# A change to a kernel

A Trainium2 kernel in raw Bass. Each change is traced through the code before it is run; then its result is given, and at the end why.

## The inputs

From the reference program:

~~~python
D_MODEL = 2048
BATCH = 1
SEQ = 512
DEPTH = 2
CHUNK = 64
Q_BLOCK = 128
PLE_DIM = 256
HEAD_DIM = 128
N_HEADS_FOX = D_MODEL // HEAD_DIM
EXPAND = 128
N_HEADS_HG = D_MODEL // EXPAND
HG_V_DIM = D_MODEL // N_HEADS_HG
EPS = 1e-6
NEG = -1e30
kernel_name = "fox_hgrn2_interleaved_sandwich_ple"
_drawn_inputs = setup_inputs
def setup_inputs(seed: int = 0) -> dict:
    key = jax.random.key(seed)
    ks = jax.random.split(key, 16)
    D, H = D_MODEL, N_HEADS_FOX
    n_fox = (DEPTH + 1) // 2
    n_hg = DEPTH // 2
    nrm = lambda k, shape, fan: jax.random.normal(k, shape, jnp.float32) * fan ** -0.5
    gain = lambda k, shape: 1.0 + 0.05 * jax.random.normal(k, shape, jnp.float32)
    return {
        "x": jax.random.normal(ks[0], (BATCH, SEQ, D), jnp.float32),
        "p": jax.random.normal(ks[1], (DEPTH, BATCH, SEQ, PLE_DIM), jnp.float32),
        "w_in_fox": nrm(ks[2], (n_fox, D, 4 * D + H), D),
        "b_f_fox": jax.random.uniform(ks[3], (n_fox, H), jnp.float32, 1.0, 4.0),
        "g_q_fox": gain(ks[4], (n_fox, HEAD_DIM)),
        "g_k_fox": gain(ks[5], (n_fox, HEAD_DIM)),
        "w_out_fox": nrm(ks[6], (n_fox, D, D), D),
        "w_in_hg": nrm(ks[7], (n_hg, D, 4 * D), D),
        "lb_logits": 0.1 * jax.random.normal(ks[8], (DEPTH, D), jnp.float32),
        "g_o_hg": gain(ks[9], (n_hg, HG_V_DIM)),
        "w_out_hg": nrm(ks[10], (n_hg, D, D), D),
        "pre_norm": gain(ks[11], (DEPTH, D)),
        "post_norm": gain(ks[12], (DEPTH, D)),
        "w_pe": nrm(ks[13], (DEPTH, PLE_DIM, D), PLE_DIM),
        "w_pg": nrm(ks[14], (DEPTH, D, D), D),
    }
def setup_inputs(seed=0):
    import zlib
    import numpy as np
    out = dict(_drawn_inputs(seed))
    spreads = {}
    factors = {'lb_logits': 8.0}
    for name, (base, spread) in spreads.items():
        noise = np.random.default_rng([zlib.crc32(name.encode()), seed]).standard_normal(out[name].shape)
        drawn = base * np.exp(spread * noise) if base else spread * noise
        out[name] = __import__('jax').numpy.asarray(drawn.astype(out[name].dtype))
    for name, factor in factors.items():
        out[name] = (out[name] * factor).astype(out[name].dtype)
    return out
~~~

## The kernel

This version passes the check below. Parts that the changes do not touch are left out, as marked.

~~~python
from contextlib import ExitStack
import concourse.bass as bass
from concourse import mybir
F32 = mybir.dt.float32
F32R = mybir.dt.float32r
U8 = mybir.dt.uint8
ALU = mybir.AluOpType
ACT = mybir.ActivationFunctionType
AX = mybir.AxisListType
P = 128
S = 512
D = 2048
KT = D // P
TB = S // P
H = D // P
PLE = 256
PK = PLE // P
EPS = 1e-6
NEG = -1e30
LEVELS = 7
UB = 8
UPT = KT // UB
PE_UNITS = PK * KT // UB
RAW, RING = 2, 4
NORM_LAG = 3
HI_AHEAD, LO_AHEAD = 3, 2
U_PE = 0
U_F = U_PE + 2 * PE_UNITS
U_FOX = U_F + UPT
U_OUT = [U_FOX + 4 * UPT * H, 0]
U_PG = [U_OUT[0] + UPT * KT, 0]
U_HG = U_PG[0] + UPT * KT
U_OUT[1] = U_HG + 4 * UPT * H
U_PG[1] = U_OUT[1] + UPT * KT
U_END = U_PG[1] + UPT * KT
T_PE = 0
T_F = T_PE + 2 * KT
T_FOX = T_F + 1
T_OUT = [T_FOX + 4 * H, 0]
T_PG = [T_OUT[0] + KT, 0]
T_HG = T_PG[0] + KT
T_OUT[1] = T_HG + 4 * H
T_PG[1] = T_OUT[1] + KT
N_HG = T_FOX + 4 * H
FOX_FILL = {0: [(0, 0, 8)], 1: [(1, 0, 4)], 3: [(1, 4, 8)], 4: [(2, 0, 7)], 5: [(3, 0, 2)], 6: [(3, 2, 5)],
            7: [(3, 5, 7)]}
HG_FILL = {0: [(0, 0, 3)], 1: [(0, 3, 6)], 2: [(0, 6, 8)], 3: [(1, 0, 3)], 4: [(1, 3, 6)], 5: [(1, 6, 8)],
           6: [(2, 0, 3)], 7: [(2, 3, 6)], 8: [(2, 6, 7), (3, 0, 1)], 9: [(3, 1, 4)], 10: [(3, 4, 6)], 12: [(3, 6, 7)]}
FOX_HI = {0: (0, 2, []), 1: (2, 8, [3]), 2: (8, 15, []), 3: (0, 0, [4]), 5: (0, 0, [5])}
FOX_LO = {0: (0, 2, []), 1: (2, 6, []), 2: (6, 9, []), 3: (9, 11, [2]), 4: (11, 15, [3]), 6: (0, 0, [4]),
          7: (0, 0, [5])}
HG_HI = {0: (0, 6, []), 1: (6, 10, [3]), 2: (10, 15, []), 3: (0, 0, [4]), 5: (0, 0, [5])}
HG_LO = {0: (0, 6, []), 1: (6, 8, [2]), 2: (8, 11, [3]), 3: (11, 15, []), 4: (0, 0, [4]), 5: (0, 0, [5])}
G_PRE, G_POST, G_LB, G_Q, G_K, G_O, G_ROWS = 0, 2 * KT, 4 * KT, 6 * KT, 6 * KT + 1, 6 * KT + 2, 6 * KT + 3
def trunk(nc, x, p, w_in_fox, b_f_fox, g_q_fox, g_k_fox, w_out_fox, w_in_hg, lb_logits, g_o_hg,
          w_out_hg, pre_norm, post_norm, w_pe, w_pg, c_ident, c_causal, c_levels, out):
    pe_scr = nc.dram_tensor("pe_scr", (2 * KT, P, S), F32, kind="Internal").ap()
    c_scr = nc.dram_tensor("c_scr", (H, S), F32, kind="Internal").ap()
    def rows_of(w):
        return w.rearrange("(k p) n -> p k n", p=P)
# ... lines 61 to 66 left out
    with ctx:
        def sb(name, shape, dt=F32):
            return ctx.enter_context(nc.sbuf_tensor(name, shape, dt))
        def sem(name):
            return ctx.enter_context(nc.semaphore(name))
        ctx.enter_context(nc.allow_non_contiguous_dma(reason="one column of forget biases"))
        hT = sb("hT", [P, KT, S])
        xhi = sb("xhi", [P, KT, S], F32R)
        xlo = sb("xlo", [P, KT, S], F32R)
        yT = sb("yT", [P, KT, S])
# ... lines 77 to 81 left out
        ones = sb("ones", [P, P])
        causal = sb("causal", [P, P])
        levels = sb("levels", [P, LEVELS, S // 2], U8)
        gcol = sb("gcol", [P, P])
# ... lines 86 to 91 left out
        def wk(i, n=1):
            return work[:, i * S:(i + n) * S]
# ... lines 94 to 99 left out
        sq2, acc = [wk(5), wk(6)], wk(13)
        tg2, pe2, hout2, ostage2 = [wk(0), wk(1)], [wk(2), wk(3)], [wk(7), wk(8)], [wk(9), wk(10)]
# ... lines 102 to 107 left out
        FR = slice(P - 32, P)
        bank = [ctx.enter_context(nc.psum_tensor(f"bank{i}", [P, S], F32)) for i in range(8)]
        w_loaded = [sem(f"w_loaded{i}") for i in range(RAW)]
        hi_done, lo_done, w_used = sem("hi_done"), sem("lo_done"), sem("w_used")
        embed_done, tile_out = sem("embed_done"), sem("tile_out")
        xhi_done, x_ready = sem("xhi_done"), sem("x_ready")
        acc_zero, sq_done, acc_step = sem("acc_zero"), sem("sq_done"), sem("acc_step")
        norm_done, norm_rms, norm_ready = sem("norm_done"), sem("norm_rms"), sem("norm_ready")
        y_ready, yo_ready, yn_ready, hn_ready = sem("y_ready"), sem("yo_ready"), sem("yn_ready"), sem("hn_ready")
        tg_ready, h_new = sem("tg_ready"), sem("h_new")
# ... lines 118 to 143 left out
        def wait(eng, s, value):
            if not (isinstance(value, int) and value <= 0):
                eng.wait_ge(s, value)
        def end_of(k):
            return 2 * UPT - 1 if isinstance(k, int) and k == 0 else UPT * k + UPT
        def loop(eng, first, last, body):
            with eng.Fori(first, last) as i:
                body(i)
# ... lines 152 to 154 left out
            def load(u, i, per, src, k=UB):
                n = u + per * i
                if not isinstance(n, int) or n >= RAW:
                    sp.wait_ge(lo_done, n - RAW + 1)
                dst = raw[:, u % RAW, :].rearrange("p (k n) -> p k n", k=k)
                sp.dma_start(dst, src).then_inc(w_loaded[u % RAW], 16)
            def tile_units(u, i, per, w, col):
                for j in range(UPT):
                    load(u + j, i, per, w[:, UB * j:UB * (j + 1), bass.ds(col, P)])
# ... lines 164 to 175 left out
            def fox_head(n):
                for j in range(4):
                    tile_units(U_FOX + UPT * j, n - 1, 4 * UPT, wf, n * P + (j * D - P))
            def hg_head(n):
                for j, part in enumerate((2, 1, 0, 3)):
                    tile_units(U_HG + UPT * j, n - 1, 4 * UPT, wh, n * P + (part * D - P))
            def square(u, w):
                def pair(i):
                    for j in range(2):
                        tile_units(u + UPT * j, i, 2 * UPT, w, (2 * i + j) * P)
                for m in range(2 * UPT):
                    half, j = m // 2, m % 2
                    load(u + m, 0, 0, w[:, UB * half:UB * (half + 1), j * P:(j + 1) * P])
                loop(sp, 2, KT // 2 + 1, lambda i: pair(i - 1))
# ... lines 190 to 196 left out
        def _(pool):
# ... lines 198 to 200 left out
            def load_x(k, slot):
                if not (isinstance(k, int) and k < 4):
                    pool.wait_ge(x_turned, k - 3)
                pool.dma_start(xstage[slot].rearrange("p (t n) -> p t n", t=TB),
                               x_tok[:, :, bass.ds(k * P, P)]).then_inc(x_in[slot], 16)
# ... lines 206 to 211 left out
            def embed_unit(i, j, loads=True):
                if loads:
                    for m in range(2):
                        load_x(4 * i + 2 * j + m + 4, 2 * j + m)
                for f in range(4):
                    pool.wait_ge(tile_out, 8 * i + 4 * j + f + 1)
                    pool.dma_start(pe_scr[8 * i + 4 * j + f], pe_tile[f]).then_inc(pe_stored[f], 16)
# ... lines 219 to 224 left out
            def decay_row(g):
                if not isinstance(g, int):
                    pool.wait_ge(negm_ready, TB * g)
                pool.dma_start(ckb, c_scr[bass.ds(g, 1), :].to_broadcast([P, S])).then_inc(ck_in, 16)
                pool.wait_ge(ck_in, 16 * g + 16)
                pool.tensor_tensor(ckm.rearrange("p (t n) -> p t n", t=TB),
                                   ckb.rearrange("p (t n) -> p t n", t=TB),
                                   causal[:, :].unsqueeze(1).to_broadcast([P, TB, P]),
                                   ALU.subtract).then_inc(ckm_ready, 1)
            pool.wait_ge(const_in, 32)
            pool.wait_ge(f_ln, 2)
            pool.wait_ge(cq_ready, 1)
            decay_row(0)
            loop(pool, 1, H, decay_row)
            for lay in range(2):
                def add_h(k, lay=lay):
                    pool.wait_ge(yn_ready, KT * lay + k + 1)
                    pool.tensor_tensor(hT[:, k], hT[:, k], yT[:, k], ALU.add).then_inc(hn_ready, 1)
                loop(pool, 0, KT, add_h)
                def load_pe(i, lay=lay):
                    for j in range(2):
                        if not isinstance(i, int):
                            pool.wait_ge(h_new, KT * lay + 2 * i + j - 1)
                        pool.dma_start(pe2[j], pe_scr[KT * lay + 2 * i + j]).then_inc(pe_in[j], 16)
                def store_out(i):
                    for j in range(2):
                        pool.wait_ge(out_staged, 2 * i + j + 1)
                        pool.dma_start(out_tok[:, :, bass.ds((2 * i + j) * P, P)],
                                       ostage2[j].rearrange("p (t n) -> p t n", t=TB)).then_inc(out_stored[j], 16)
# ... lines 254 to 260 left out
                    def turn(i):
                        load_pe(i)
                        store_out(i - 1)
# ... lines 264 to 268 left out
        def _(act):
            def split(u, i=0, per=0):
                n = u + per * i
                if isinstance(n, int) and n >= U_END:
                    return
                act.wait_ge(w_loaded[u % RAW], 16 * (u // RAW + 1) + (16 * per // RAW) * i)
                wait(act, w_used, n - RING + 1)
                act.activation(whi[:, u % RING].rearrange("p k n -> p (k n)"), raw[:, u % RAW, :],
                               ACT.Copy).then_inc(hi_done, 1)
            def split_x(src, scale_at=None, ready=None, base=0):
                def one(k):
                    if ready is not None:
                        act.wait_ge(ready, base + k + 1)
                    scale = 1.0 if scale_at is None else gcol[:, bass.ds(scale_at + k, 1)]
                    act.activation(xhi[:, k], src[:, k], ACT.Copy, scale=scale).then_inc(xhi_done, 1)
                loop(act, 0, KT, one)
            def split_y(lay, k):
                act.wait_ge(y_ready, KT * lay + k + 1)
                act.activation(xhi[:, k], yT[:, k], ACT.Copy).then_inc(xhi_done, 1)
            def token_rms(stage):
                act.wait_ge(norm_done, stage + 1)
                act.activation(rinv[:, :], bank[7][:, :], ACT.Sqrt, bias=eps_c, scale=1.0 / D).then_inc(norm_rms, 1)
            act.wait_ge(g_turned, 1)
            act.activation(gcol[:, 0:G_ROWS], bank[7][:, 0:G_ROWS], ACT.Copy).then_inc(g_ready, 1)
            for n in range(2 * PK):
                act.wait_ge(pt_p, n + 1)
                act.activation(xhi[:, KT - 2 * PK + n], bank[2 + n][:, :], ACT.Copy).then_inc(phi_done, 1)
            for u in range(HI_AHEAD):
                split(u)
            act.wait_ge(p_ready, 2 * PK)
            def take_x(k, slot):
                act.wait_ge(x_turned, k + 1)
                act.activation(hT[:, k], bank[2 + slot][:, :], ACT.Copy).then_inc(h_ready, 1)
                wait(act, acc_step, k - 1)
                act.activation(sq2[slot], bank[2 + slot][:, :], ACT.Square).then_inc(sq_done, 1)
            def split_h(k):
                act.wait_ge(h_ready, k + 1)
                act.activation(xhi[:, k], hT[:, k], ACT.Copy,
                               scale=gcol[:, G_PRE + k:G_PRE + k + 1]).then_inc(xhi_done, 1)
            act.wait_ge(lb_sem, 2)
            act.activation(lbc[:, 0:2], lbc[:, 0:2], ACT.Exp).then_inc(lb_exp, 1)
            for u in range(2 * PE_UNITS):
                split(U_PE + u + HI_AHEAD)
                for slot in range(2):
                    take_x(2 * u + slot, slot)
                split_h(u)
            for k in range(2 * PE_UNITS, KT):
                if k == KT - 2 * PK:
                    act.wait_ge(w_used, U_F)
                split_h(k)
            split(U_F + HI_AHEAD)
            token_rms(0)
            split(U_F + 1 + HI_AHEAD)
            act.wait_ge(f_pre, 1)
            act.activation(fa[FR, :], fl[FR, :], ACT.Abs).then_inc(f_exp, 1)
            act.wait_ge(f_exp, 1)
            act.activation(fa[FR, :], fa[FR, :], ACT.Exp, scale=-1.0).then_inc(f_exp, 1)
            act.wait_ge(f_exp, 2)
            act.activation(fa[FR, :], fa[FR, :], ACT.Ln, bias=one_c[FR, :]).then_inc(f_ln, 1)
            def fox_head(h, proj=True, attn=True, first=False, fill=None):
                g = h - 1
                for u in range(4 * UPT):
# ... lines 331 to 334 left out
                    if first and u == 4:
                        act.wait_ge(f_turned, 1)
                        act.activation(cq[:, :, :], bank[6][:, 0:TB * 32].rearrange("p (t n) -> p t n", t=TB),
                                       ACT.Copy).then_inc(cq_ready, 1)
                        for n in range(4):
                            act.wait_ge(pe_stored[n], 16 * (KT // 2))
# ... lines 341 to 368 left out
            def hg_head(h, proj=True, attn=True, first=False, fill=None):
                g = h - 1
                for u in range(4 * UPT):
# ... lines 372 to 392 left out
                    if attn and u == 6:
                        act.wait_ge(ostat_done, g + 1)
                        act.activation(osq, bank[7][:, :], ACT.Sqrt, bias=eps_c, scale=1.0 / P).then_inc(orms_ready, 1)
                    if proj and u == 7:
                        act.wait_ge(tile_out, N_HG + 4 * h + 3)
                        act.activation(tq_t, q_t, ACT.Tanh).then_inc(tq_ready, 1)
            for lay, head in enumerate((fox_head, hg_head)):
                head(0, attn=False, first=True)
                loop(act, 1, H, head)
                def fill(u, lay=lay):
                    first, last, units = (FOX_HI, HG_HI)[lay].get(u, (0, 0, []))
                    for k in range(first, last):
                        split_y(lay, k)
                    for m in units:
                        split(U_OUT[lay] + m)
                act.wait_ge(w_used, U_OUT[lay])
                head(H, proj=False, fill=fill)
                split_y(lay, KT - 1)
                split(U_OUT[lay] + 2 * UPT + 2)
                def out_pair(i, lay=lay):
                    for j in range(2):
                        if not isinstance(i, int):
                            for m in range(UPT):
                                split(U_OUT[lay] + UPT * j + m + HI_AHEAD, i, 2 * UPT)
                        k = 2 * i + j
                        act.wait_ge(yo_ready, KT * lay + k + 1)
                        if not isinstance(i, int):
                            act.wait_ge(acc_step, KT * (2 * lay + 1) + k - 1)
                        act.activation(sq2[j], yT[:, k], ACT.Square).then_inc(sq_done, 1)
                out_pair(0)
                loop(act, 1, KT // 2, out_pair)
                split(U_PG[lay] + HI_AHEAD)
                token_rms(2 * lay + 1)
                split_x(hT, ready=hn_ready, base=KT * lay)
                for m in range(HI_AHEAD + 1, HI_AHEAD + 2 * UPT):
                    split(U_PG[lay] + m)
                def gate_pair(i, lay=lay):
                    for j in range(2):
                        k = 2 * i + j
                        if not (isinstance(i, int) and i == 0):
                            for m in range(UPT):
                                split(U_PG[lay] + UPT * j + m + HI_AHEAD, i, 2 * UPT)
                        act.wait_ge(w_used, U_PG[lay] + end_of(k))
                        if not isinstance(i, int):
                            act.wait_ge(h_new, KT * lay + k - 1)
                        act.activation(tg2[j], bank[T_PG[lay] % 2 ^ j][:, :], ACT.Tanh, scale=0.5).then_inc(tg_ready, 1)
                        if lay == 0:
                            act.wait_ge(h_new, k + 1)
                            if not isinstance(i, int):
                                act.wait_ge(acc_step, 2 * KT + k - 1)
                            act.activation(sq2[j], hT[:, k], ACT.Square).then_inc(sq_done, 1)
                        elif not (isinstance(k, int) and k == 0):
                            stage_out(k - 1, 1 - j)
                def stage_out(k, slot):
                    act.wait_ge(outT_done, k + 1)
                    if not isinstance(k, int):
                        if slot == 0:
                            act.wait_ge(out_stored[0], 8 * k)
                        else:
                            act.wait_ge(out_stored[1], 8 * k - 8)
                    elif k >= 2:
                        act.wait_ge(out_stored[slot], 16 * (k // 2))
                    act.activation(ostage2[slot], bank[2 + slot][:, :], ACT.Copy).then_inc(out_staged, 1)
                gate_pair(0)
                if lay == 0:
                    loop(act, 1, KT // 2, gate_pair)
                    act.wait_ge(w_used, U_HG)
                    split_x(hT, scale_at=G_PRE + KT)
                else:
                    gate_pair(1)
                    loop(act, 2, KT // 2 - 1, gate_pair)
                    gate_pair(KT // 2 - 1)
                    stage_out(KT - 1, 1)
        @block.vector
        def _(dve):
            steps = {"fixed": 0, "turn": None}
            def link(ins):
                ins.then_inc(v_step, 1)
                steps["fixed"] += 1
                turn = steps["turn"]
                dve.wait_ge(v_step, steps["fixed"] if turn is None else steps["fixed"] + turn)
            def linked_loop(first, last, links, body):
                start = steps["fixed"]
                with dve.Fori(first, last) as i:
                    steps["turn"] = links * (i - first)
                    body(i)
                    steps["turn"] = None
                assert steps["fixed"] == start + links, steps["fixed"] - start
                steps["fixed"] = start + links * (last - first)
            def split(u, i=0, per=0):
                n = u + per * i
                if isinstance(n, int) and n >= U_END:
                    return
                dve.wait_ge(hi_done, n + 1)
                wait(dve, w_used, n - RING + 1)
                dve.tensor_tensor(wlo[:, u % RING].rearrange("p k n -> p (k n)"), raw[:, u % RAW, :],
                                  whi[:, u % RING].rearrange("p k n -> p (k n)").bitcast(F32),
                                  ALU.subtract).then_inc(lo_done, 1)
            def split_one(stage, src, k):
                dve.wait_ge(xhi_done, KT * stage + k + 1)
                dve.tensor_tensor(xlo[:, k], src[:, k], xhi[:, k].bitcast(F32), ALU.subtract).then_inc(x_ready, 1)
            def split_scaled(stage, scale_at):
                def one(k):
                    dve.wait_ge(xhi_done, KT * stage + k + 1)
                    dve.scalar_tensor_tensor(xlo[:, k], hT[:, k], gcol[:, bass.ds(scale_at + k, 1)],
                                             xhi[:, k].bitcast(F32), ALU.mult, ALU.subtract).then_inc(x_ready, 1)
                loop(dve, 0, KT, one)
            def zero_acc():
                link(dve.memset(acc, 0.0))
            def add_square(k, stage, slot):
                dve.wait_ge(sq_done, KT * stage + k + 1)
                wait(dve, acc_step, KT * stage + k)
                dve.tensor_tensor(acc, acc, sq2[slot], ALU.add).then_inc(acc_step, 1)
            def token_rinv(stage):
                dve.wait_ge(norm_rms, stage + 1)
                dve.reciprocal(rinv[:, :], rinv[:, :]).then_inc(norm_ready, 1)
                dve.wait_ge(norm_ready, stage + 1)
            def take_tile(t0, used, dst, halve=False):
                dve.wait_ge(w_used, used)
                src = bank[t0 % 2][:, :]
                if halve:
                    dve.scalar_tensor_tensor(dst, src, 0.5, rinv[:, :], ALU.mult, ALU.mult).then_inc(tile_out, 1)
                else:
                    dve.tensor_tensor(dst, src, rinv[:, :], ALU.mult).then_inc(tile_out, 1)
            dve.memset(small[:, 2:3], 0.0)
            dve.memset(ones[:, :], 1.0).then_inc(const_set, 1)
            dve.memset(eps_c, EPS)
            dve.memset(one_c, 1.0)
            dve.memset(acc, 0.0)
            link(dve.memset(small[:, 3:4], 0.0))
            for n in range(2 * PK):
                dve.wait_ge(phi_done, n + 1)
                dve.tensor_tensor(xlo[:, KT - 2 * PK + n], bank[2 + n][:, :],
                                  xhi[:, KT - 2 * PK + n].bitcast(F32), ALU.subtract).then_inc(p_ready, 1)
            for u in range(LO_AHEAD):
                split(u)
# ... lines 529 to 542 left out
            lower, upper = lbc[:, 4], lbc[:, 5]
            def split_h(k):
                dve.wait_ge(xhi_done, k + 1)
                dve.scalar_tensor_tensor(xlo[:, k], hT[:, k], gcol[:, G_PRE + k:G_PRE + k + 1],
                                         xhi[:, k].bitcast(F32), ALU.mult, ALU.subtract).then_inc(x_ready, 1)
            for u in range(2 * PE_UNITS):
                split(U_PE + u + LO_AHEAD)
                for f in range(4):
                    if f < 3:
                        dve.wait_ge(embed_done, 3 * u + f + 1)
                    else:
                        dve.wait_ge(w_used, u + 1)
                    wait(dve, pe_stored[f], 16 * u)
                    dve.tensor_copy(pe_tile[f], bank[embed_banks[f]][:, :]).then_inc(tile_out, 1)
                    if f == 1 and u:
                        add_square(2 * u - 1, 0, 1)
                    if f == 3:
                        add_square(2 * u, 0, 0)
                split_h(u)
            add_square(KT - 1, 0, 1)
            for k in range(2 * PE_UNITS, KT):
                split_h(k)
            split(U_F + LO_AHEAD)
            token_rinv(0)
            split(U_F + 1 + LO_AHEAD)
            dve.wait_ge(const_in, 32)
# ... lines 569 to 573 left out
            link(dve.memset(fone, 1.0))
            dve.wait_ge(w_used, U_F + UPT)
            dve.tensor_tensor(fl[FR, :], bank[T_F % 2][FR, :], rinv[FR, :], ALU.mult).then_inc(tile_out, 1)
            dve.wait_ge(tile_out, T_F + 1)
            dve.wait_ge(bias_in, 16)
            dve.tensor_scalar(fl[FR, :], fl[FR, :], bf_c[FR, :], None, ALU.add).then_inc(f_pre, 1)
            dve.wait_ge(f_ln, 1)
            dve.scalar_tensor_tensor(fl[FR, :], fl[FR, :], 0.0, fa[FR, :], ALU.min, ALU.subtract).then_inc(f_ln, 1)
            dve.wait_ge(f_ln, 2)
            dve.tensor_tensor_scan(fc[FR, :], fone[FR, :], fl[FR, :], 0.0, ALU.mult, ALU.add).then_inc(f_cum, 1)
            def fox_head(h, proj=True, attn=True, fill=None):
                g = h - 1
                for u in range(4 * UPT):
# ... lines 587 to 634 left out
            def score_of(t):
                return {0: bank[6][:, 384:512], 1: bank[7][:, 0:256], 2: bank[6][:, 0:384], 3: bank[5][:, :]}[t]
            def pairs(tile, n):
                return tile.rearrange("p (b e n) -> p b e n", e=2, n=n)
            def tree_of(lv):
                if lv == 0:
                    return f_t
                at = S - (S >> (lv - 1))
                return tree[:, at:at + (S >> lv)]
            def hg_head(h, proj=True, attn=True, first=False, fill=None):
# ... lines 645 to 661 left out
                for u in range(4 * UPT):
# ... lines 663 to 715 left out
                    if attn and u == 7:
                        dve.wait_ge(hg_tz, g + 1)
                        link(dve.scalar_tensor_tensor(tz_t, tz_t, 1.0, z_t, ALU.add, ALU.mult))
                        dve.tensor_tensor(yT[:, g], o_t, tz_t, ALU.mult).then_inc(y_ready, 1)
            for lay, (head, links) in enumerate(((fox_head, 4), (hg_head, 6))):
                if lay:
                    head(0, attn=False, first=True)
                else:
                    head(0, attn=False)
                linked_loop(1, H, links, head)
                def fill(u, lay=lay):
                    first, last, units = (FOX_LO, HG_LO)[lay].get(u, (0, 0, []))
                    for k in range(first, last):
                        split_one(3 * lay + 1, yT, k)
                    for m in units:
                        split(U_OUT[lay] + m)
                head(H, proj=False, fill=fill)
                split_one(3 * lay + 1, yT, KT - 1)
                zero_acc()
                def out_pair(i, lay=lay):
                    for j in range(2):
                        k = 2 * i + j
                        if not isinstance(i, int):
                            for m in range(UPT):
                                split(U_OUT[lay] + UPT * j + m + LO_AHEAD, i, 2 * UPT)
                        dve.wait_ge(w_used, U_OUT[lay] + end_of(k))
                        dve.tensor_copy(yT[:, k], bank[T_OUT[lay] % 2 ^ j][:, :]).then_inc(yo_ready, 1)
                        add_square(k, 2 * lay + 1, j)
                out_pair(0)
                loop(dve, 1, KT // 2, out_pair)
                for m in range(LO_AHEAD, 2 * UPT):
                    split(U_PG[lay] + m)
                token_rinv(2 * lay + 1)
                def scale_y(k, lay=lay):
                    dve.scalar_tensor_tensor(yT[:, k], yT[:, k], gcol[:, bass.ds(G_POST + KT * lay + k, 1)],
                                             rinv[:, :], ALU.mult, ALU.mult).then_inc(yn_ready, 1)
                def scale_and_split(k, lay=lay):
                    scale_y(k)
                    split_one(3 * lay + 2, hT, k - NORM_LAG)
                for k in range(NORM_LAG):
                    scale_y(k)
                loop(dve, NORM_LAG, KT, scale_and_split)
                for k in range(KT - NORM_LAG, KT):
                    split_one(3 * lay + 2, hT, k)
                for m in range(2 * UPT, LO_AHEAD + 2 * UPT):
                    split(U_PG[lay] + m)
                if lay == 0:
                    zero_acc()
                def gate_pair(i, lay=lay):
                    for j in range(2):
                        k = 2 * i + j
                        if not (isinstance(i, int) and i == 0):
                            for m in range(UPT):
                                split(U_PG[lay] + UPT * j + m + LO_AHEAD, i, 2 * UPT)
                        dve.wait_ge(tg_ready, KT * lay + k + 1)
                        dve.wait_ge(pe_in[j], 16 * (KT // 2) * lay + 16 * i + 16)
                        link(dve.scalar_tensor_tensor(tg2[j], tg2[j], 1.0, pe2[j], ALU.add, ALU.mult))
                        if lay and not isinstance(i, int):
                            dve.wait_ge(outT_done, k - 1)
                        dst = hout2[j] if lay else hT[:, k]
                        dve.scalar_tensor_tensor(dst, tg2[j], 0.5, hT[:, k], ALU.mult, ALU.add).then_inc(h_new, 1)
                        if lay == 0:
                            add_square(k, 2, j)
                gate_pair(0)
                if lay == 0:
                    linked_loop(1, KT // 2, 2, gate_pair)
                    split_scaled(3, G_PRE + KT)
                else:
                    linked_loop(1, KT // 2 - 1, 2, gate_pair)
                    dve.wait_ge(outT_done, KT - 2)
                    gate_pair(KT // 2 - 1)
        @block.tensor
        def _(pe):
            def product(dst, u, b, k, first, last):
                hi, lo = whi[:, u % RING, b], wlo[:, u % RING, b]
                pe.matmul(dst, hi, xhi[:, k], start=first, stop=False)
                pe.matmul(dst, hi, xlo[:, k], start=False, stop=False)
                return pe.matmul(dst, lo, xhi[:, k], start=False, stop=last)
            def unit(u, i, per, t0, t, half, freed=tile_out, stage=None, mid=None):
                pe.wait_ge(lo_done, u + per * i + 1)
                if half == 0:
                    wait(pe, freed, t - 1)
                for b in range(UB):
                    k = UB * half + b
                    if stage is not None:
                        pe.wait_ge(x_ready, KT * stage + k + 1)
                    ins = product(bank[t0 % 2][:, :], u, b, k, k == 0, k == KT - 1)
                    if b == UB // 2 - 1 and mid is not None:
                        mid()
                ins.then_inc(w_used, 1)
            def piece(u0, t0, stage, m, first, last):
                half, j = m // 2, m % 2
                if first == 0:
                    pe.wait_ge(lo_done, u0 + m + 1)
                for b in range(first, last):
                    k = UB * half + b
                    pe.wait_ge(x_ready, KT * stage + k + 1)
                    ins = product(bank[(t0 + j) % 2][:, :], u0 + m, b, k, k == 0, k == KT - 1)
                    if b == UB - 1:
                        ins.then_inc(w_used, 1)
            def turn(dst, src, n, ins=None):
                for t in range(n):
                    ins = pe.transpose(dst[:, t * P:(t + 1) * P], src[:, t * P:(t + 1) * P], ident[:, :])
                return ins
            def sum_squares(stage):
                pe.wait_ge(acc_step, KT * (stage + 1))
                pe.matmul(bank[7][:, :], ones[:, :], acc, start=True, stop=True).then_inc(norm_done, 1)
            pe.wait_ge(gvec_in, 112)
            pe.transpose(bank[7][:, 0:G_ROWS], grow[0:G_ROWS, :], ident[0:G_ROWS, 0:G_ROWS]).then_inc(g_turned, 1)
            for i in range(2):
                pe.wait_ge(p_in[i], 16)
                for k in range(PK):
                    for t in range(TB):
# ... lines 829 to 833 left out
            def turn_x(k):
                pe.wait_ge(x_in[k % 4], 16 * (k // 4) + 16)
                wait(pe, sq_done, k - 1)
                turn(bank[2 + k % 2], xstage[k % 4], TB).then_inc(x_turned, 1)
            for u in range(2 * PE_UNITS):
                i, j = u // PE_UNITS, u % PE_UNITS
                pe.wait_ge(lo_done, u + 1)
                for f in range(4):
                    wait(pe, tile_out, 4 * u + f - 3)
                    for k in range(PK):
                        at = KT - 2 * PK + PK * i + k
# ... lines 845 to 851 left out
            def turn_c():
                pe.wait_ge(f_cum, 1)
                for t in range(TB):
                    ins = pe.transpose(bank[6][:, 32 * t:32 * (t + 1)], fc[FR, t * P:(t + 1) * P], ident[FR, FR])
                ins.then_inc(f_turned, 1)
# ... lines 857 to 899 left out
            def hg_head(h, proj=True, attn=True, first=False, fill=None):
                g = h - 1
                def level(lv):
                    n = 1 << lv
                    pe.wait_ge(level_ready, (LEVELS + 1) * g + lv + 1)
                    if lv >= 2:
                        pe.wait_ge(att_ready, LEVELS * g + lv - 1)
                    for t in range(TB):
                        rhs = q_t[:, t * P:(t + 1) * P].rearrange("p (b e n) -> p b e n", e=2, n=n)[:, :, 1]
                        dst = bank[2 + lv % 2][:, t * P // 2:(t + 1) * P // 2].rearrange("p (b n) -> p b n", n=n)
                        ins = pe.matmul(dst, k_t[:, t * P:(t + 1) * P], rhs, start=True, stop=True)
                    ins.then_inc(level_done, 1)
                def slot(n):
# ... lines 913 to 942 left out
                    if n == 12:
                        pe.wait_ge(osq_ready, g + 1)
                        pe.matmul(bank[7][:, :], ones[:, :], osq, start=True, stop=True).then_inc(ostat_done, 1)
                for u in range(4 * UPT):
                    if attn:
# ... lines 948 to 959 left out
            for lay, head in enumerate((fox_head, hg_head)):
                head(0, attn=False, first=True)
                loop(pe, 1, H, head)
                def fill(n, lay=lay):
                    for m, b0, b1 in (FOX_FILL, HG_FILL)[lay].get(n, []):
                        if (m, b0) == (1, 0):
                            pe.wait_ge(tile_out, (T_FOX, N_HG)[lay] + 4 * H)
                        piece(U_OUT[lay], T_OUT[lay], 3 * lay + 1, m, b0, b1)
                head(H, proj=False, fill=fill)
                for m in (2, 3):
                    piece(U_OUT[lay], T_OUT[lay], 3 * lay + 1, m, UB - 1, UB)
                def out_pair(i, lay=lay):
                    for j in range(2):
                        for half in range(UPT):
                            unit(U_OUT[lay] + UPT * j + half, i, 2 * UPT, T_OUT[lay] + j,
                                 2 * i + j + KT * lay, half, freed=yo_ready)
                loop(pe, 1, KT // 2, out_pair)
                sum_squares(2 * lay + 1)
                for m in (0, 2):
                    for b in range(UB):
                        for j in range(2):
                            piece(U_PG[lay], T_PG[lay], 3 * lay + 2, m + j, b, b + 1)
                def gate_pair(i, lay=lay):
                    for j in range(2):
                        k = 2 * i + j
                        for half in range(UPT):
                            unit(U_PG[lay] + UPT * j + half, i, 2 * UPT, T_PG[lay] + j,
                                 k + KT * lay, half, freed=tg_ready)
                            if lay:
                                if isinstance(i, int) and j == 0:
                                    turn_out(half, half)
                                elif half == 0:
                                    turn_out(k - 1, 1 - j)
                def turn_out(k, slot):
                    pe.wait_ge(h_new, KT + k + 1)
                    wait(pe, out_staged, k - 1)
                    turn(bank[2 + slot], hout2[slot], TB).then_inc(outT_done, 1)
                if lay == 0:
# ... lines 998 to 1002 left out
_INS = ["x", "p", "w_in_fox", "b_f_fox", "g_q_fox", "g_k_fox", "w_out_fox", "w_in_hg", "lb_logits", "g_o_hg",
        "w_out_hg", "pre_norm", "post_norm", "w_pe", "w_pg"]
def kernel(**inputs):
# ... lines 1006 to 1020 left out
    for name in _INS + list(consts):
        a = consts[name] if name in consts else _np.ascontiguousarray(inputs[name])
        arrays[f"in_{name}_dram"] = a
        args.append(nc.dram_tensor(f"in_{name}_dram", a.shape, _mybir.dt.from_np(a.dtype), kind="ExternalInput").ap())
    args.append(nc.dram_tensor("out_0_dram", (1, S, D), _mybir.dt.float32, kind="ExternalOutput").ap())
# ... lines 1026 to 1029 left out
~~~

## The check

Each version is built for the chip and then run in the instruction-level simulator with its race detector on. The run must end, and the outputs must be finite and agree with the reference within bounds. A version can fail by a data race, a semaphore race, a deadlock, NaN or inf, wrong values, a read of memory that it has not written, or a refusal by the build. The simulator fills memory that was never written with NaN and refuses most reads of bytes that still belong to an earlier tile. The race detector takes semaphore waits and drains, with what follows from them, as order. Queue order serves between TensorE's matmuls and transposes, except in the row-tile case below; on another engine it does not order a compute instruction's write after an earlier compute instruction's read, whatever the distance. It also counts as data races, when nothing orders them, two engines on one PSUM bank and 32-partition quadrant, reads included; two matmuls from different row tiles of one tiling mode into one bank and quadrant; and two Pool instructions in which different Q7 cores both read or both write the same 16 partitions, the cores being counted from each operand's start partition. A wait on an engine's compute instruction covers its earlier compute instructions. Most reads of SBUF or PSUM bytes last written under another tensor's name are refused, padding included.

## Change 1, to the kernel above

~~~diff
--- before.py
+++ after.py
@@ -23,6 +23,7 @@
 PE_UNITS = PK * KT // UB
 RAW, RING = 2, 4
 NORM_LAG = 3
+GATE_BANKS = [4, 5]
 HI_AHEAD, LO_AHEAD = 3, 2
 U_PE = 0
 U_F = U_PE + 2 * PE_UNITS
@@ -47,10 +48,9 @@
 HG_FILL = {0: [(0, 0, 3)], 1: [(0, 3, 6)], 2: [(0, 6, 8)], 3: [(1, 0, 3)], 4: [(1, 3, 6)], 5: [(1, 6, 8)],
            6: [(2, 0, 3)], 7: [(2, 3, 6)], 8: [(2, 6, 7), (3, 0, 1)], 9: [(3, 1, 4)], 10: [(3, 4, 6)], 12: [(3, 6, 7)]}
 FOX_HI = {0: (0, 2, []), 1: (2, 8, [3]), 2: (8, 15, []), 3: (0, 0, [4]), 5: (0, 0, [5])}
-FOX_LO = {0: (0, 2, []), 1: (2, 6, []), 2: (6, 9, []), 3: (9, 11, [2]), 4: (11, 15, [3]), 6: (0, 0, [4]),
-          7: (0, 0, [5])}
+FOX_LO = {3: [2], 4: [3], 6: [4], 7: [5]}
 HG_HI = {0: (0, 6, []), 1: (6, 10, [3]), 2: (10, 15, []), 3: (0, 0, [4]), 5: (0, 0, [5])}
-HG_LO = {0: (0, 6, []), 1: (6, 8, [2]), 2: (8, 11, [3]), 3: (11, 15, []), 4: (0, 0, [4]), 5: (0, 0, [5])}
+HG_LO = {1: [2], 2: [3], 4: [4], 5: [5]}
 G_PRE, G_POST, G_LB, G_Q, G_K, G_O, G_ROWS = 0, 2 * KT, 4 * KT, 6 * KT, 6 * KT + 1, 6 * KT + 2, 6 * KT + 3
 def trunk(nc, x, p, w_in_fox, b_f_fox, g_q_fox, g_k_fox, w_out_fox, w_in_hg, lb_logits, g_o_hg,
           w_out_hg, pre_norm, post_norm, w_pe, w_pg, c_ident, c_causal, c_levels, out):
@@ -237,6 +237,11 @@
             decay_row(0)
             loop(pool, 1, H, decay_row)
             for lay in range(2):
+                def split_y(k, lay=lay):
+                    pool.wait_ge(xhi_done, KT * (3 * lay + 1) + k + 1)
+                    pool.tensor_tensor(xlo[:, k], yT[:, k], xhi[:, k].bitcast(F32),
+                                       ALU.subtract).then_inc(x_ready, 1)
+                loop(pool, 0, KT - 1, split_y)
                 def add_h(k, lay=lay):
                     pool.wait_ge(yn_ready, KT * lay + k + 1)
                     pool.tensor_tensor(hT[:, k], hT[:, k], yT[:, k], ALU.add).then_inc(hn_ready, 1)
@@ -275,13 +280,16 @@
                 wait(act, w_used, n - RING + 1)
                 act.activation(whi[:, u % RING].rearrange("p k n -> p (k n)"), raw[:, u % RAW, :],
                                ACT.Copy).then_inc(hi_done, 1)
-            def split_x(src, scale_at=None, ready=None, base=0):
+            def split_h(lay, first, last, scaled=False):
                 def one(k):
-                    if ready is not None:
-                        act.wait_ge(ready, base + k + 1)
-                    scale = 1.0 if scale_at is None else gcol[:, bass.ds(scale_at + k, 1)]
-                    act.activation(xhi[:, k], src[:, k], ACT.Copy, scale=scale).then_inc(xhi_done, 1)
-                loop(act, 0, KT, one)
+                    if not scaled:
+                        act.wait_ge(hn_ready, KT * lay + k + 1)
+                    scale = gcol[:, bass.ds(G_PRE + KT + k, 1)] if scaled else 1.0
+                    act.activation(xhi[:, k], hT[:, k], ACT.Copy, scale=scale).then_inc(xhi_done, 1)
+                if last - first == 1:
+                    one(first)
+                else:
+                    loop(act, first, last, one)
             def split_y(lay, k):
                 act.wait_ge(y_ready, KT * lay + k + 1)
                 act.activation(xhi[:, k], yT[:, k], ACT.Copy).then_inc(xhi_done, 1)
@@ -301,7 +309,7 @@
                 act.activation(hT[:, k], bank[2 + slot][:, :], ACT.Copy).then_inc(h_ready, 1)
                 wait(act, acc_step, k - 1)
                 act.activation(sq2[slot], bank[2 + slot][:, :], ACT.Square).then_inc(sq_done, 1)
-            def split_h(k):
+            def split_x(k):
                 act.wait_ge(h_ready, k + 1)
                 act.activation(xhi[:, k], hT[:, k], ACT.Copy,
                                scale=gcol[:, G_PRE + k:G_PRE + k + 1]).then_inc(xhi_done, 1)
@@ -311,11 +319,11 @@
                 split(U_PE + u + HI_AHEAD)
                 for slot in range(2):
                     take_x(2 * u + slot, slot)
-                split_h(u)
+                split_x(u)
             for k in range(2 * PE_UNITS, KT):
                 if k == KT - 2 * PK:
                     act.wait_ge(w_used, U_F)
-                split_h(k)
+                split_x(k)
             split(U_F + HI_AHEAD)
             token_rms(0)
             split(U_F + 1 + HI_AHEAD)
@@ -417,16 +425,18 @@
                         k = 2 * i + j
                         act.wait_ge(yo_ready, KT * lay + k + 1)
                         if not isinstance(i, int):
-                            act.wait_ge(acc_step, KT * (2 * lay + 1) + k - 1)
+                            act.wait_ge(acc_step, (KT - 1) * (2 * lay + 1) + k - 1)
                         act.activation(sq2[j], yT[:, k], ACT.Square).then_inc(sq_done, 1)
                 out_pair(0)
                 loop(act, 1, KT // 2, out_pair)
                 split(U_PG[lay] + HI_AHEAD)
                 token_rms(2 * lay + 1)
-                split_x(hT, ready=hn_ready, base=KT * lay)
-                for m in range(HI_AHEAD + 1, HI_AHEAD + 2 * UPT):
-                    split(U_PG[lay] + m)
-                def gate_pair(i, lay=lay):
+                split_h(lay, 0, KT - 2)
+                for m in (1, 2):
+                    split(U_PG[lay] + HI_AHEAD + m)
+                    split_h(lay, KT - 3 + m, KT - 2 + m)
+                split(U_PG[lay] + HI_AHEAD + 3)
+                def gate_pair(i, lay=lay, last=False):
                     for j in range(2):
                         k = 2 * i + j
                         if not (isinstance(i, int) and i == 0):
@@ -435,11 +445,14 @@
                         act.wait_ge(w_used, U_PG[lay] + end_of(k))
                         if not isinstance(i, int):
                             act.wait_ge(h_new, KT * lay + k - 1)
-                        act.activation(tg2[j], bank[T_PG[lay] % 2 ^ j][:, :], ACT.Tanh, scale=0.5).then_inc(tg_ready, 1)
+                        src = bank[GATE_BANKS[j] if isinstance(i, int) and i == 0 else T_PG[lay] % 2 ^ j]
+                        act.activation(tg2[j], src[:, :], ACT.Tanh, scale=0.5).then_inc(tg_ready, 1)
+                        if last and j == 1:
+                            split_h(lay, 0, 3, scaled=True)
                         if lay == 0:
                             act.wait_ge(h_new, k + 1)
                             if not isinstance(i, int):
-                                act.wait_ge(acc_step, 2 * KT + k - 1)
+                                act.wait_ge(acc_step, 2 * (KT - 1) + k - 1)
                             act.activation(sq2[j], hT[:, k], ACT.Square).then_inc(sq_done, 1)
                         elif not (isinstance(k, int) and k == 0):
                             stage_out(k - 1, 1 - j)
@@ -455,9 +468,9 @@
                     act.activation(ostage2[slot], bank[2 + slot][:, :], ACT.Copy).then_inc(out_staged, 1)
                 gate_pair(0)
                 if lay == 0:
-                    loop(act, 1, KT // 2, gate_pair)
-                    act.wait_ge(w_used, U_HG)
-                    split_x(hT, scale_at=G_PRE + KT)
+                    loop(act, 1, KT // 2 - 1, gate_pair)
+                    gate_pair(KT // 2 - 1, last=True)
+                    split_h(lay, 3, KT, scaled=True)
                 else:
                     gate_pair(1)
                     loop(act, 2, KT // 2 - 1, gate_pair)
@@ -491,17 +504,19 @@
             def split_one(stage, src, k):
                 dve.wait_ge(xhi_done, KT * stage + k + 1)
                 dve.tensor_tensor(xlo[:, k], src[:, k], xhi[:, k].bitcast(F32), ALU.subtract).then_inc(x_ready, 1)
-            def split_scaled(stage, scale_at):
+            def split_scaled(stage, scale_at, first, last):
                 def one(k):
                     dve.wait_ge(xhi_done, KT * stage + k + 1)
                     dve.scalar_tensor_tensor(xlo[:, k], hT[:, k], gcol[:, bass.ds(scale_at + k, 1)],
                                              xhi[:, k].bitcast(F32), ALU.mult, ALU.subtract).then_inc(x_ready, 1)
-                loop(dve, 0, KT, one)
+                loop(dve, first, last, one)
             def zero_acc():
                 link(dve.memset(acc, 0.0))
             def add_square(k, stage, slot):
+                if isinstance(k, int) and k == KT - 1:
+                    return
                 dve.wait_ge(sq_done, KT * stage + k + 1)
-                wait(dve, acc_step, KT * stage + k)
+                wait(dve, acc_step, (KT - 1) * stage + k)
                 dve.tensor_tensor(acc, acc, sq2[slot], ALU.add).then_inc(acc_step, 1)
             def token_rinv(stage):
                 dve.wait_ge(norm_rms, stage + 1)
@@ -559,7 +574,6 @@
                     if f == 3:
                         add_square(2 * u, 0, 0)
                 split_h(u)
-            add_square(KT - 1, 0, 1)
             for k in range(2 * PE_UNITS, KT):
                 split_h(k)
             split(U_F + LO_AHEAD)
@@ -724,12 +738,10 @@
                     head(0, attn=False)
                 linked_loop(1, H, links, head)
                 def fill(u, lay=lay):
-                    first, last, units = (FOX_LO, HG_LO)[lay].get(u, (0, 0, []))
-                    for k in range(first, last):
-                        split_one(3 * lay + 1, yT, k)
-                    for m in units:
+                    for m in (FOX_LO, HG_LO)[lay].get(u, []):
                         split(U_OUT[lay] + m)
                 head(H, proj=False, fill=fill)
+                dve.wait_ge(x_ready, KT * (3 * lay + 1) + KT - 1)
                 split_one(3 * lay + 1, yT, KT - 1)
                 zero_acc()
                 def out_pair(i, lay=lay):
@@ -742,7 +754,8 @@
                         dve.tensor_copy(yT[:, k], bank[T_OUT[lay] % 2 ^ j][:, :]).then_inc(yo_ready, 1)
                         add_square(k, 2 * lay + 1, j)
                 out_pair(0)
-                loop(dve, 1, KT // 2, out_pair)
+                loop(dve, 1, KT // 2 - 1, out_pair)
+                out_pair(KT // 2 - 1)
                 for m in range(LO_AHEAD, 2 * UPT):
                     split(U_PG[lay] + m)
                 token_rinv(2 * lay + 1)
@@ -757,11 +770,11 @@
                 loop(dve, NORM_LAG, KT, scale_and_split)
                 for k in range(KT - NORM_LAG, KT):
                     split_one(3 * lay + 2, hT, k)
-                for m in range(2 * UPT, LO_AHEAD + 2 * UPT):
-                    split(U_PG[lay] + m)
+                    if k >= KT - 2:
+                        split(U_PG[lay] + 2 * UPT + k - KT + 2)
                 if lay == 0:
                     zero_acc()
-                def gate_pair(i, lay=lay):
+                def gate_pair(i, lay=lay, last=False):
                     for j in range(2):
                         k = 2 * i + j
                         if not (isinstance(i, int) and i == 0):
@@ -774,12 +787,15 @@
                             dve.wait_ge(outT_done, k - 1)
                         dst = hout2[j] if lay else hT[:, k]
                         dve.scalar_tensor_tensor(dst, tg2[j], 0.5, hT[:, k], ALU.mult, ALU.add).then_inc(h_new, 1)
+                        if last and j == 1:
+                            split_scaled(3, G_PRE + KT, 0, 3)
                         if lay == 0:
                             add_square(k, 2, j)
                 gate_pair(0)
                 if lay == 0:
-                    linked_loop(1, KT // 2, 2, gate_pair)
-                    split_scaled(3, G_PRE + KT)
+                    linked_loop(1, KT // 2 - 1, 2, gate_pair)
+                    gate_pair(KT // 2 - 1, last=True)
+                    split_scaled(3, G_PRE + KT, 3, KT)
                 else:
                     linked_loop(1, KT // 2 - 1, 2, gate_pair)
                     dve.wait_ge(outT_done, KT - 2)
@@ -803,14 +819,14 @@
                     if b == UB // 2 - 1 and mid is not None:
                         mid()
                 ins.then_inc(w_used, 1)
-            def piece(u0, t0, stage, m, first, last):
+            def piece(u0, banks, stage, m, first, last):
                 half, j = m // 2, m % 2
                 if first == 0:
                     pe.wait_ge(lo_done, u0 + m + 1)
                 for b in range(first, last):
                     k = UB * half + b
                     pe.wait_ge(x_ready, KT * stage + k + 1)
-                    ins = product(bank[(t0 + j) % 2][:, :], u0 + m, b, k, k == 0, k == KT - 1)
+                    ins = product(bank[banks[j]][:, :], u0 + m, b, k, k == 0, k == KT - 1)
                     if b == UB - 1:
                         ins.then_inc(w_used, 1)
             def turn(dst, src, n, ins=None):
@@ -818,8 +834,10 @@
                     ins = pe.transpose(dst[:, t * P:(t + 1) * P], src[:, t * P:(t + 1) * P], ident[:, :])
                 return ins
             def sum_squares(stage):
-                pe.wait_ge(acc_step, KT * (stage + 1))
-                pe.matmul(bank[7][:, :], ones[:, :], acc, start=True, stop=True).then_inc(norm_done, 1)
+                pe.wait_ge(acc_step, (KT - 1) * (stage + 1))
+                pe.matmul(bank[7][:, :], ones[:, :], acc, start=True, stop=False)
+                pe.wait_ge(sq_done, KT * (stage + 1))
+                pe.matmul(bank[7][:, :], ones[:, :], sq2[1], start=False, stop=True).then_inc(norm_done, 1)
             pe.wait_ge(gvec_in, 112)
             pe.transpose(bank[7][:, 0:G_ROWS], grow[0:G_ROWS, :], ident[0:G_ROWS, 0:G_ROWS]).then_inc(g_turned, 1)
             for i in range(2):
@@ -964,10 +982,10 @@
                     for m, b0, b1 in (FOX_FILL, HG_FILL)[lay].get(n, []):
                         if (m, b0) == (1, 0):
                             pe.wait_ge(tile_out, (T_FOX, N_HG)[lay] + 4 * H)
-                        piece(U_OUT[lay], T_OUT[lay], 3 * lay + 1, m, b0, b1)
+                        piece(U_OUT[lay], [T_OUT[lay] % 2, T_OUT[lay] % 2 ^ 1], 3 * lay + 1, m, b0, b1)
                 head(H, proj=False, fill=fill)
                 for m in (2, 3):
-                    piece(U_OUT[lay], T_OUT[lay], 3 * lay + 1, m, UB - 1, UB)
+                    piece(U_OUT[lay], [T_OUT[lay] % 2, T_OUT[lay] % 2 ^ 1], 3 * lay + 1, m, UB - 1, UB)
                 def out_pair(i, lay=lay):
                     for j in range(2):
                         for half in range(UPT):
@@ -978,7 +996,7 @@
                 for m in (0, 2):
                     for b in range(UB):
                         for j in range(2):
-                            piece(U_PG[lay], T_PG[lay], 3 * lay + 2, m + j, b, b + 1)
+                            piece(U_PG[lay], GATE_BANKS, 3 * lay + 2, m + j, b, b + 1)
                 def gate_pair(i, lay=lay):
                     for j in range(2):
                         k = 2 * i + j
~~~

### Trace

**Step 1. Hunks in order.**
- Constants: `GATE_BANKS = [4, 5]` is new. `FOX_LO` and `HG_LO` become plain unit lists: fox 2, 3, 4, 5 and hg 2, 3, 4, 5.
- Pool: `split_y` writes `xlo[:, k]` for k = 0..14 in each layer. It waits on `xhi_done` and increments `x_ready`.
- ACT: `split_x` becomes `split_h(lay, first, last, scaled)`, and the old `split_h` is renamed `split_x`.
- ACT `out_pair` and `gate_pair`: `acc_step` targets go from KT to KT - 1 per stage. Gate pair 0 reads banks 4 and 5. The last layer-0 gate pair is peeled with `last=True`, and `act.wait_ge(w_used, U_HG)` is gone.
- ACT pre-gate `split` calls are interleaved with `split_h`.
- DVE: `split_scaled` takes a range. `add_square` returns for integer k = 15 and counts 15 steps per stage. The stage-0 call for k = 15 is removed.
- DVE `fill` only splits weights, and a wait on `x_ready` follows the head.
- DVE `out_pair`: the loop is cut to 1..6 and `out_pair(KT // 2 - 1)` is called with a Python integer.
- DVE gate: two PG splits are interleaved, and the last layer-0 pair is peeled.
- PE: `piece` takes a bank list. `sum_squares` is two accumulating matmuls, `acc` and then `sq2[1]`. The PG pieces go to banks 4 and 5.

**Step 2. Pool's new split.** Pool runs `tensor_tensor` on `yT`, `xhi` and `xlo`, all SBUF, so there is no PSUM operand. Is `yT[:, k]` ready? ACT's `split_y` waits `y_ready` and then increments `xhi_done`. Pool waits for `KT * (3 * lay + 1) + k + 1`, which is 17 for k = 0 in layer 0. Stage 0 supplies only 16, so 17 is the right tile. Could PE still be reading old `xlo`? ACT's `act.wait_ge(w_used, U_OUT[lay])` stands before any stage-1 `xhi` write and passes on through `xhi_done`.

**Step 3. Two engines on `x_ready`.** Pool makes increments 17..31, and DVE makes the 32nd after `dve.wait_ge(x_ready, KT * (3 * lay + 1) + KT - 1)`, a wait for 31. For layer 1, Pool's first increment needs `xhi_done` of stage 4. That comes from ACT after `y_ready`, which DVE issues after its stage-2 and stage-3 splits. The two sources never overlap.

**Step 4. Accumulator counts.** Stage 0: the trips u = 0..7 call `add_square(2u - 1)` and `add_square(2u)`, so k = 0..14 gives 15 steps. `sum_squares(0)` waits `acc_step` 15 and `sq_done` 16, then adds `sq2[1]`, where k = 15 was squared (slot 1). The first matmul starts the group and the second accumulates, both on bank 7 and both on TensorE. `sq2[1]` is `wk(6)`. Whether a head reuses that slot is in the left-out lines. ACT's next write of it as `sq2[1]` comes after `token_rms` has waited `norm_done`. Middle trip, stage 1, k = 8: ACT waits 15 + 7 = 22, which is `add_square(6)` complete. That agrees.

**Step 5. DVE `out_pair`, peeled last trip.** Peeling turns k into an integer, so that `add_square(15)` can return. What else in that body depends on the type of `i`? The unchanged lines read:
`if not isinstance(i, int):`
`for m in range(UPT):`
`split(U_OUT[lay] + UPT * j + m + LO_AHEAD, i, 2 * UPT)`.
With UPT = 2 and LO_AHEAD = 2, trip i splits units U_OUT + 4i + 2..5.
- `fill` covers units 2, 3, 4, 5, and `out_pair(0)` splits none.
- i = 1 covers 6..9.
- i = 6, now the last loop trip, covers 26..29.
- i = 7 should cover 30, 31, 32, 33. The call `out_pair(7)` has an integer `i`, so it splits nothing.

Units 30 and 31 of the out projection, and units 0 and 1 of the gate projection, lose their `wlo` split and their `lo_done` increments.

**Step 6. Does another place supply them?** The next DVE code is `for m in range(LO_AHEAD, 2 * UPT): split(U_PG[lay] + m)`, which covers only PG units 2 and 3. In the printed code `lo_done` is incremented only inside DVE's `split`. The left-out DVE head lines come earlier or in the next layer, so they cannot follow this point in layer 0. Nothing supplies units 30..33.

**Step 7. Following the stop.** After i = 6, `lo_done` is U_OUT + 30. PE's trip i = 7, j = 0, half = 0 is unit 28, then 29; these need U_OUT + 29 and U_OUT + 30, and run. `w_used` reaches U_OUT + 30. DVE's `out_pair(7)`, k = 14, waits U_OUT + `end_of(14)` = U_OUT + 30 and passes. It copies and increments `yo_ready`, ACT squares, and `add_square(14)` runs.

For k = 15, DVE waits `w_used` at U_OUT + 32. PE's unit 30 begins with `pe.wait_ge(lo_done, u + per * i + 1)`, which is U_OUT + 31, while `lo_done` stays at U_OUT + 30. DVE waits for PE, and PE waits for a split that DVE does not issue. SP also stops: loading unit 32 needs `lo_done` at U_OUT + 31. ACT's `split` of unit 32 then waits for that load. Every engine in the chain is stopped.

**Step 8. Could the fill numbering be off by four and hide this?** Before the change `FOX_LO` listed units 2, 3, 4, 5, the loop ran to i = 7 and reached 33, and the following lines began at PG unit 2, which is 34. That tiling is exact, so the four missing units are real.

**Step 9. Remaining places, briefly.** ACT's `out_pair` still uses `loop(act, 1, KT // 2, out_pair)`, so the high halves are intact up to the stalled load. In the peeled layer-0 gate pair the splits are guarded by `not (isinstance(i, int) and i == 0)`, so i = 7 still splits there. That is a different guard from `out_pair`. The removed `w_used` wait is replaced by `end_of(15)` = 32, which is U_PG + 32 = U_HG, waited before `split_h(lay, 0, 3, scaled=True)`. The missing `h_new` wait for integer `i` is covered in layer 0 by `act.wait_ge(h_new, k + 1)` of the tile before. `GATE_BANKS` is first used after the stall, and who else holds banks 4 and 5 is in left-out lines.

**Step 10. Weighing.** The fault of steps 5 to 7 is certain on every schedule and is met in layer 0's out projection, before the new gate banks and the peeled gate pair. The earlier new accesses (Pool's split, the split `acc` sum) close as far as the printed lines go, with the reuse of `wk(6)` unseen. The forecast is that the run stops with PE waiting on `lo_done` and DVE waiting on `w_used`.

Verdict before the run: it deadlocks (chance of passing: 3 in 100).

### Result

The version deadlocked.

~~~text
DeadlockException: Deadlock detected!
simulate(): machine quiescent with 5 timeline(s) still parked — deadlock:
  Core 0: SP waits for DVE, DVE waits for ACT, ACT waits for SP.
  The program has branches, so an instruction said to be still to come may never run.
  Core 0: SP is stuck at I-210 (DMACopy, kernel.py:160): lo_done (Sem103) is 168 and must be >= 169. DVE I-2364 (TensorTensor, kernel.py:501) would add 1, but comes 4 instructions after I-2358, where DVE is stuck; 45 more instructions would add to it.
  Core 0: DVE is stuck at I-2358 (EventSemaphore, just before kernel.py:520): sq_done (Sem110) is 30 and must be >= 31. ACT I-1157 (Activation, kernel.py:429) adds 1 on each pass of its loop, and ACT is stuck in that loop at I-1140; 11 more instructions would add to it.
  Core 0: ACT is stuck at I-1140 (RegisterAlu, just before kernel.py:281): w_loaded0 (Sem100) is 1360 and must be >= 1376. SP I-210 (DMACopy, kernel.py:160) would add 16, but SP is stuck at it; 15 more instructions would add to it.
  Core 0: PE is stuck at I-4368 (EventSemaphore, just before kernel.py:807): lo_done (Sem103) is 168 and must be >= 169. DVE I-2364 (TensorTensor, kernel.py:501) would add 1, but comes 4 instructions after I-2358, where DVE is stuck; 45 more instructions would add to it.
  Core 0: PL is stuck at I-6041 (FusedRegOps, just before kernel.py:247): yn_ready (Sem117) is 0 and must be >= 1. DVE I-2371 (TensorScalarPtr, kernel.py:763) would add 1, but comes 8 instructions after I-2358, where DVE is stuck; 7 more instructions would add to it.
~~~

## Trying a fix

Steps 5 to 7 found it: PE's 169 for `lo_done` is U_OUT[0] + 31, missing at 168. SP's same 169 holds back unit 170, whose load is ACT's 1376. Only DVE stops earlier than traced: `add_square(14)` wants `sq_done` 31. The guard must exempt only trip 0.

~~~diff
--- before.py
+++ after.py
@@ -748,5 +748,5 @@
                     for j in range(2):
                         k = 2 * i + j
-                        if not isinstance(i, int):
+                        if not (isinstance(i, int) and i == 0):
                             for m in range(UPT):
                                 split(U_OUT[lay] + UPT * j + m + LO_AHEAD, i, 2 * UPT)
~~~

Trip 7 again splits U_OUT + 30 to 33 in both layers, so `lo_done` meets PG units 2 and 3 without a gap, while `add_square(15)` still returns. Trip 0 still splits nothing. The peeled gate pairs and counts of 15 close in the printed lines. The risk is a second fault that the stop hid: another user of banks 4 and 5, or a head that reuses `wk(6)` while `sum_squares(2)` reads it, both in left-out lines. Chance of passing: 84 in 100.

The patched version passed the check.

The run confirms the cause: with the four splits of trip 7 back, the whole check passes, though the patched version was not run on a chip. "Only DVE stops earlier than traced" is false, since ACT also stops earlier, before squaring tile 14. The patch cures the fault and gives up none of the change. The forecast's worries about banks 4 and 5 and `wk(6)` were guesses at left-out lines; the pass shows no fault there.

## Why change 1 failed

A wait for at least a count is met only if the increments already made, with those that can still come while the engine waits, reach the count. In DVE's `out_pair` the increments were emitted under `if not isinstance(i, int):`, a test that stood for "not trip 0". It was harmless before the change, because trip 7 ran inside the loop with a non-integer `i`. Called with the integer 7, the body skips its four splits, so `lo_done` stays at 168 and the waits for 169 are never met.

The rule is the code's own semaphore arithmetic. A chip would hang too: the Trainium skill's page Debugging Trainium Hangs lists unsatisfiable semaphore waits as a cause of hangs.

The trace in hindsight. Steps 5 and 6 decided it; the four missing units are right.

Step 7 is false at "ACT squares, and `add_square(14)` runs" and at "For k = 15, DVE waits `w_used` at U_OUT + 32". ACT splits unit 169, stops at unit 170 and never squares tile 14, so DVE stops in `add_square(14)`. Its "DVE waits for PE" falls with them: DVE waits for ACT.

Step 10 is false for the same reason at "DVE waiting on `w_used`": DVE waits on `sq_done`. PE waiting on `lo_done` is right.

The patched version's pass is consistent with the closures on Pool's split and the split sum. Reuse of `wk(6)` and the owners of banks 4 and 5 rested on left-out lines; the pass, with those lines in place, shows no fault there and settles nothing about the chip.

To carry over. When a trip of a loop is peeled into a call with a Python integer, check every `isinstance(i, int)` guard in that body and recount the units and increments which that trip still emits.
